# A change to a kernel

A Trainium2 kernel in Tile. Each change is traced through the code before it is run; then its result is given, and at the end why.

## The inputs

From the reference program:

~~~python
D_MODEL = 1024
BATCH = 1
SEQ = 512
DEPTH = 2
GRID_W = 64
CTX_LEN = 256
HEAD_DIM = 64
MIX_GROUP_WIDTH = D_MODEL // 2
ROPE_THETA = 10000.0
BLOCK_Q = 128
NORM_EPS = 1e-6
NEG_INF = -1e30
MLP_HIDDEN = 4 * D_MODEL
A_HEADS = MIX_GROUP_WIDTH // HEAD_DIM
A_KV_HEADS = A_HEADS // 4
B_HEADS = MIX_GROUP_WIDTH // HEAD_DIM
B_WIDTH = B_HEADS * HEAD_DIM
B_DECAY_LORA = 64
B_AAA_LORA = 64
B_GATE_LORA = 128
B_GN_EPS = 64e-5
B_IN = 3 * B_WIDTH + 2 * B_DECAY_LORA + 2 * B_AAA_LORA + B_GATE_LORA
C_HEADS = MIX_GROUP_WIDTH // HEAD_DIM
C_KV_HEADS = C_HEADS // 4
WINDOW = 128
D_HEAD_DIM = 64
D_HEADS = MIX_GROUP_WIDTH // D_HEAD_DIM
D_INNER = D_HEADS * D_HEAD_DIM
D_GROUPS = 2
D_STATE = 128
D_CONV = 5
D_XBC = D_INNER + 2 * D_GROUPS * D_STATE
CHUNK = 128
N_EVEN = (DEPTH + 1) // 2
N_ODD = DEPTH // 2
AB_SIZES = (A_HEADS * HEAD_DIM, A_KV_HEADS * HEAD_DIM, A_KV_HEADS * HEAD_DIM, B_IN)
AB_IN = sum(AB_SIZES)
CD_IN = sum(CD_SIZES)
F32 = jnp.float32
~~~

The reference program's inputs, by name, type and shape:

~~~text
x: float32 [1, 512, 1024]
c: float32 [1, 1024]
ctx: float32 [1, 256, 1024]
c_ctx: float32 [1024]
w_mod: float32 [2, 1024, 6144]
b_mod: float32 [2, 6144]
norm_mix: float32 [2, 1024]
norm_mlp: float32 [2, 1024]
w_out: float32 [2, 1024, 1024]
mlp_w1: float32 [2, 1024, 4096]
mlp_w2: float32 [2, 4096, 1024]
final_norm: float32 [1024]
ab_w_in: float32 [1, 1024, 2688]
a_q_norm: float32 [1, 64]
a_k_norm: float32 [1, 64]
b_mu_prev: float32 [1, 1920]
b_mu_next: float32 [1, 1920]
b_w0: float32 [1, 2, 512]
b_w2: float32 [1, 2, 64, 512]
b_a0: float32 [1, 2, 512]
b_a2: float32 [1, 2, 64, 512]
b_g2: float32 [1, 128, 512]
b_k_k: float32 [1, 512]
b_k_a: float32 [1, 512]
b_r_k: float32 [1, 8, 64]
b_ln_w: float32 [1, 512]
b_ln_b: float32 [1, 512]
cd_w_in: float32 [1, 1024, 2320]
c_sink: float32 [1, 8]
d_conv_w: float32 [1, 5, 1024]
d_conv_b: float32 [1, 1024]
d_dt_bias: float32 [1, 2, 8]
d_A_log: float32 [1, 2, 8]
d_D: float32 [1, 8]
d_norm_w: float32 [1, 512]
~~~

## The kernel

This version passes the check below. Parts that the changes do not touch are left out, as marked.

~~~python
import math
from contextlib import ExitStack
import numpy as np
import concourse.bass as bass
import concourse.tile as tile
from concourse import mybir
from concourse._compat import with_exitstack
F32 = mybir.dt.float32
F32R = mybir.dt.float32r
AF = mybir.ActivationFunctionType
ALU = mybir.AluOpType
AX = mybir.AxisListType
PSUM = bass.MemoryType.PSUM
DRAM = bass.MemoryType.DRAM
P = 128
D = 1024
KT = 8
NCTX = 256
NLAT = 512
NT = NCTX + NLAT
NTT = NT // P
MLPG = 8
EPS = 1e-6
GN_EPS = 64e-5
DECAY = math.exp(-0.5)
C = 32
NCH = NT // C
WINDOW = 128
CTX_SEG = (0, NCTX, 1)
LAT_SEG = (NCTX, NLAT, 0)
TILES = ((0, 1, 2, 3, 4, 5), (1, 0, 5, 4, 3, 2))
F1_ORDER = ["B0", "B1", "C0", "C1", "x0", "x1", "x2", "x3", "k", "v", "q0", "q1", "q2", "q3"]
CONV_INDEX = {n: i for i, n in enumerate(["x0", "x1", "x2", "x3", "B0", "B1", "C0", "C1"])}
F_ORDER = ["wd", "ad", "gd"] + [f"{n}{p}" for p in range(4) for n in "krv"]
F_INDEX = {n: i for i, n in enumerate(
    ["r0", "r1", "r2", "r3", "k0", "k1", "k2", "k3", "v0", "v1", "v2", "v3", "wd", "ad", "gd"])}
class Cols:
    def __init__(self):
        self.at, self.parts, self.n = {}, [], 0
    def add(self, name, a):
        a = np.asarray(a)
        a = a.reshape(P, -1)
        self.at[name] = (self.n, a.shape[1])
        self.parts.append(a)
        self.n += a.shape[1]
    def array(self):
        return np.ascontiguousarray(np.concatenate(self.parts, axis=1))
def feat(a):
    a = np.asarray(a)
    a = a.reshape(a.shape[:-1] + (a.shape[-1] // P, P))
    return np.moveaxis(a, -1, 0).reshape(P, -1)
def constants():
# ... lines 53 to 64 left out
    c.add("perm", perm)
    tok = np.arange(NLAT)
    inv = (f(10000.0) ** (-np.arange(16, dtype=f) / f(16))).astype(f)
    pos = np.where((d < 32)[:, None], (tok // 64)[None, :], (tok % 64)[None, :]).astype(f)
    ang = pos * inv[d % 16][:, None]
    c.add("cos", np.cos(ang).astype(f))
    c.add("sin", (np.sin(ang) * np.where(d % 32 < 16, -1, 1)[:, None]).astype(f))
    s = p % 32
# ... lines 73 to 91 left out
def constants_a():
    sm = np.ones((P, NT), np.float32)
    sm[:, ::C] = 0
    return sm
# ... lines 96 to 117 left out
    def rows(a):
        return np.broadcast_to(np.asarray(a).reshape(1, -1), (P, np.asarray(a).size))
# ... lines 120 to 124 left out
QPERM = np.concatenate([np.concatenate([np.arange(64) + 64 * h, np.arange(64) + 64 * (h + 4)]) for h in range(4)])
def tiles_k(w):
    k, n = w.shape
    return np.ascontiguousarray(w.reshape(k // P, P, n // P, P).transpose(2, 1, 0, 3).reshape(n // P, P, k))
# ... lines 129 to 156 left out
def tile_trunk(ctx: ExitStack, tc: tile.TileContext, t: dict, out, cc: Cols, pc: Cols):
    nc = tc.nc
    V, A, G, T = nc.vector, nc.scalar, nc.gpsimd, nc.tensor
    def pool(name, bufs=1, space=bass.MemoryType.SB, stack=ctx):
        return stack.enter_context(tc.tile_pool(name=name, bufs=bufs, space=space))
    cp = pool("const")
    wp = pool("weights")
    dr = pool("dram", 1, DRAM)
    cst = cp.tile([P, cc.n], F32, name="cst")
    par = cp.tile([P, pc.n], F32, name="par")
    nc.sync.dma_start(par, t["par"])
    nc.sync.dma_start(cst, t["const"])
    def K(name, a=0, n=None):
        s, w = cc.at[name]
        return cst[:, s + a:s + (w if n is None else a + n)]
    def Q(name, a=0, n=None):
        s, w = pc.at[name]
        return par[:, s + a:s + (w if n is None else a + n)]
    ident, ones = K("ident"), K("ones")
    banks = {}
    def psum_pool(name, stack, **tags):
        p = pool(name, 1, PSUM, stack)
        banks.clear()
        for tag, (bufs, n) in tags.items():
            banks[tag] = (p, bufs, n)
    def psum(tag, name):
        p, bufs, n = banks[tag]
        return p.tile([P, 512 * n], F32, tag=tag, name=u(name), bufs=bufs)
    uid = [0]
    def u(s):
        uid[0] += 1
        return f"{s}_{uid[0]}"
    def split(hi, lo, src, lo_eng=None):
        A.activation(out=hi, in_=src, func=AF.Copy)
        (lo_eng or V).tensor_tensor(out=lo, in0=src, in1=hi.bitcast(F32), op=ALU.subtract)
    def weight(src, lo_eng=None):
        raw = wp.tile([P, 1024], F32, tag="wraw", name=u("wraw"), bufs=3)
        nc.sync.dma_start(raw, src)
        hi = wp.tile([P, 1024], F32R, tag="whi", name=u("whi"), bufs=2)
        lo = wp.tile([P, 1024], F32R, tag="wlo", name=u("wlo"), bufs=2)
        split(hi, lo, raw, lo_eng)
        return hi, lo
    def cols2(seg):
        return slice(256 + seg[0], 256 + seg[0] + seg[1])
    def product(ps, w, wcol, xh, xl, ks, segs, first=True, last=True):
        wh, wl = w
        n = len(ks)
        for j, k in enumerate(ks):
            c = slice(wcol + 128 * j, wcol + 128 * (j + 1))
            for q, (a, b) in enumerate(((wh, xh), (wh, xl), (wl, xh))):
                for s in segs:
                    T.matmul(ps[:, cols2(s)], lhsT=a[:, c], rhs=b[:, k, s[0]:s[0] + s[1]],
                             start=first and j == 0 and q == 0, stop=last and j == n - 1 and q == 2)
    modp = pool("mod")
    modT = modp.tile([P, 2, 48, 2], F32, name="modT")
    cs = modp.tile([P, KT, 32], F32, name="cs")
    V.memset(cs, 0.0)
    csg = modp.tile([P, KT * 2], F32, name="csg")
    A.activation(out=csg, in_=Q("cv"), func=AF.Sigmoid)
    V.tensor_tensor(out=cs[:, :, 0:2], in0=Q("cv").rearrange("p (k v) -> p k v", v=2),
                    in1=csg.rearrange("p (k v) -> p k v", v=2), op=ALU.mult)
    def modulation(l, j):
        ps = psum("mod", "mod")
        for k in range(KT):
            for n in range(2):
                wm = wp.tile([P, 1024], F32, tag="wraw", name=u("wmod"), bufs=3)
# ... lines 223 to 228 left out
        rows = wp.tile([P, 1024], F32, tag="wraw", name=u("mrows"), bufs=3)[:, 0:512]
        V.tensor_copy(out=rows, in_=ps)
# ... lines 231 to 238 left out
    def steps(*gens):
        for g in gens:
            yield from g
    def advance(gen):
        next(gen, None)
    def norm_scale(l, which, wname):
        a = modp.tile([P, KT, 2], F32, name=u("nscale"))
        V.scalar_tensor_tensor(out=a, in0=modT[:, l, 8 * which:8 * which + 8, :], scalar=1.0,
                               in1=Q(wname, 8 * l, 8).unsqueeze(2).to_broadcast([P, KT, 2]),
                               op0=ALU.add, op1=ALU.mult)
        return a
    def mod(l, which, k, v):
        return modT[:, l, 8 * which + k, v:v + 1]
    epsb = cp.tile([P, 4], F32, name="epsb")
    for n, e in enumerate((EPS, 1e-12, GN_EPS, 0.0)):
        V.memset(epsb[:, n:n + 1], e)
    def rms_rows(np_, x, segs, bctag):
        t0, t1 = segs[0][0], segs[-1][0] + segs[-1][1]
        acc = np_.tile([P, NT], F32, tag="nacc", name=u("nacc"))
        for k in range(KT):
            sq = np_.tile([P, NT], F32, tag="nsq", name=u("nsq"), bufs=2)
# ... lines 260 to 268 left out
        r = np_.tile([P, NTT, 2], F32, tag="nr", name=u("nr"))
        rv = r[:, i0:i1, :].rearrange("p a b -> p (a b)")
        A.activation(out=rv, in_=pr[:, 2 * i0:2 * i1], func=AF.Sqrt, scale=1.0 / D, bias=epsb[:, 0:1])
        V.reciprocal(out=rv, in_=rv)
        dg = np_.tile([P, NTT, P], F32, tag="ndiag", name=u("ndiag"))
# ... lines 274 to 279 left out
    def norm_mod(np_, x, a, l, shift, hh, hl, segs, bctag):
        bc = rms_rows(np_, x, segs, bctag)
        t0, t1 = segs[0][0], segs[-1][0] + segs[-1][1]
        for k in range(KT):
            y = np_.tile([P, NT], F32, tag="ny", name=u("ny"), bufs=2)
            for s in segs:
                ts = slice(s[0], s[0] + s[1])
                V.scalar_tensor_tensor(out=y[:, ts], in0=x[:, k, ts], scalar=a[:, k, s[2]:s[2] + 1], in1=bc[:, cols2(s)],
                                       op0=ALU.mult, op1=ALU.mult)
                A.activation(out=hh[:, k, ts], in_=y[:, ts], func=AF.Identity, bias=mod(l, shift, k, s[2]))
                V.scalar_tensor_tensor(out=hl[:, k, ts], in0=y[:, ts], scalar=mod(l, shift, k, s[2]),
                                       in1=hh[:, k, ts].bitcast(F32), op0=ALU.add, op1=ALU.subtract)
    SEGS = (CTX_SEG, LAT_SEG)
    s0 = ctx.enter_context(ExitStack())
    qD = dr.tile([5, P, NT], F32, name="qD")
    vaD = dr.tile([P, NTT, P], F32, name="vaD")
    arD = [dr.tile([NTT, P, 4, 256], F32, name=f"arD{d}") for d in (0, 1)]
    kbD = [dr.tile([NTT, P, 4, 256], F32, name=f"kbD{d}") for d in (0, 1)]
    vD = dr.tile([NT, 512], F32, name="vD")
    g1D = dr.tile([4, P, NT], F32, name="g1D")
    g2D = dr.tile([4, P, NT], F32, name="g2D")
    oD = dr.tile([KT, P, NT], F32, name="oD")
    ttD = dr.tile([3, P, 1024], F32, name="ttD")
    rwp = pool("rwkv", stack=s0)
    DD = [rwp.tile([P, 4, NCH], F32, name=f"DD{d}") for d in (0, 1)]
    sq8 = rwp.tile([P, NTT, 8], F32, name="sq8")
    with ExitStack() as sa:
        psum_pool("psA", sa, w=(2, 2), l=(1, 2), s=(1, 1), mod=(1, 1))
        hp_ = pool("h", stack=sa)
        hh = hp_.tile([P, KT, NT], F32R, name="hh")
        hl = hp_.tile([P, KT, NT], F32R, name="hl")
        with ExitStack() as sx:
            xp = pool("x0", stack=sx)
            x0 = xp.tile([P, KT, NT], F32, name="x0")
# ... lines 314 to 319 left out
        lor = ap.tile([P, 3, 512], F32, name="lor")
        nc.scalar.dma_start(lor, t["lora"].rearrange("a p n -> p a n"))
        LORA = {"w2": lor[:, 0], "a2": lor[:, 1], "g2": lor[:, 2]}
        scan = ap.tile([P, NT], F32, name="scan")
        nc.scalar.dma_start(scan, t["scan"])
        muc = ap.tile([P, 15], F32, name="muc")
        V.tensor_tensor(out=muc, in0=Q("mup"), in1=Q("mun"), op=ALU.add)
        V.tensor_scalar(out=muc, in0=muc, scalar1=-1.0, scalar2=1.0, op0=ALU.mult, op1=ALU.add)
        kac = ap.tile([P, 4], F32, name="kac")
        V.tensor_scalar(out=kac, in0=Q("ka"), scalar1=-1.0, scalar2=1.0, op0=ALU.mult, op1=ALU.add)
        def project(n):
            w = weight(t["win0"][n])
            ps = psum("w", "win")
            product(ps, w, 0, hh, hl, range(KT), SEGS)
            advance(mods)
            return ps
        mods = steps(modulation(0, 1), modulation(0, 2))
        def shifted(n, name, bufs=2, tag=None):
            ps = project(n)
            i = F_INDEX[F_ORDER[n]]
            f = ap.tile([P, NT], F32, tag=tag or name, name=u(name), bufs=bufs)
            A.activation(out=f, in_=ps[:, 256:1024], func=AF.Identity, scale=muc[:, i:i + 1])
            for s in SEGS:
                a, b, o = s[0], s[0] + s[1], 256
                V.scalar_tensor_tensor(out=f[:, a + 1:b], in0=ps[:, o + a:o + b - 1], scalar=Q("mup", i, 1), in1=f[:, a + 1:b],
                                       op0=ALU.mult, op1=ALU.add)
                V.scalar_tensor_tensor(out=f[:, a:b - 1], in0=ps[:, o + a + 1:o + b], scalar=Q("mun", i, 1), in1=f[:, a:b - 1],
                                       op0=ALU.mult, op1=ALU.add)
            return f
        def token_sums(ps, c, sq):
            for i in range(NTT):
                T.matmul(ps[:, c + 2 * i:c + 2 * i + 2], lhsT=sq[:, P * i:P * i + P], rhs=K("blk2"), start=True, stop=True)
        def token_broadcast(r, name):
            e = temp("tbc").rearrange("p (i h e) -> p i h e", i=NTT, h=2)
            V.tensor_copy(out=e, in_=r.rearrange("p (i h) -> p i h", h=2).unsqueeze(3).to_broadcast([P, NTT, 2, 64]))
            ps = psum("l", name)
            for i in range(NTT):
                T.matmul(ps[:, 256 + P * i:256 + P * i + P], lhsT=e[:, i, :, :].rearrange("p h e -> p (h e)"), rhs=ident, start=True, stop=True)
            return ps
        wd = shifted(0, "wd", 1)
        A.activation(out=wd, in_=wd, func=AF.Tanh)
        ad = shifted(1, "ad", 1)
        gd = shifted(2, "gd", 1)
        A.activation(out=gd, in_=gd, func=AF.Sigmoid)
        abm = [None] * 3
        def temp(name):
            return ap.tile([P, NT], F32, tag="temp", name=u(name), bufs=3)
        def lora(wname, d, p, src):
            ps = psum("l", "lora")
            r = slice(64 * d, 64 * d + 64)
            for s in SEGS:
                T.matmul(ps[:, cols2(s)], lhsT=LORA[wname][r, P * p:P * p + P], rhs=src[r, s[0]:s[0] + s[1]], start=True, stop=True)
            return ps[:, 256:1024]
        def ch(x):
            return x.rearrange("p (c t) -> p c t", t=C)
        def pair(p):
# ... lines 376 to 380 left out
            kr = ap.tile([P, 12], F32, tag="kr", name=u("kr"), bufs=2)
            A.activation(out=kr, in_=kps[:, 0:12], func=AF.Sqrt, bias=epsb[:, 1:2])
            V.reciprocal(out=kr, in_=kr)
            kk = ap.tile([P, NT], F32, tag="kk", name=u("kk"), bufs=2)
# ... lines 385 to 395 left out
            for d in (0, 1):
                sg = ap.tile([P, NT], F32, tag="sg", name=u("sg"), bufs=2)
                A.activation(out=sg, in_=lora("w2", d, p, wd), func=AF.Sigmoid, bias=Q("w0", 4 * d + p, 1))
                a = ap.tile([P, NT], F32, tag="aa", name=u("aa"), bufs=2)
                A.activation(out=a, in_=lora("a2", d, p, ad), func=AF.Sigmoid, bias=Q("a0", 4 * d + p, 1))
                kd_ = ap.tile([P, NT], F32, tag="kd", name=u("kd"), bufs=2)
# ... lines 402 to 406 left out
                e = ap.tile([P, NCH, C + 1], F32, tag="e", name=u("e"), bufs=2)
                ei = ap.tile([P, NCH, C + 1], F32, tag="ei", name=u("ei"), bufs=2)
# ... lines 409 to 413 left out
                ar = ap.tile([P, NCH, 2, C], F32, tag="ar", name=u("ar"), bufs=2)
                kb = ap.tile([P, NCH, 2, C], F32, tag="kb", name=u("kb"), bufs=2)
# ... lines 416 to 431 left out
            rkb = ap.tile([P, P], F32, tag="rkb", name=u("rkb"), bufs=1)
# ... lines 433 to 446 left out
        def inverse(g):
            m = ap.tile([P, 32, 32], F32, tag="im", name=u("im"), bufs=1)
            V.transpose(m.rearrange("p a b -> p (a b)"), abm[g])
            n = ap.tile([P, 32, 32], F32, tag="in", name=u("in"), bufs=1)
            G.memset(n, 0.0)
            G.memset(n.rearrange("p a b -> p (a b)")[:, ::33], 1.0)
            tmp = ap.tile([P, 256], F32, tag="it", name=u("it"), bufs=1)
# ... lines 454 to 463 left out
        for p in range(4):
# ... lines 465 to 475 left out
            while c0 < NCH:
                g, at = divmod(NCH * p + c0, 32)
                n = min(32 - at, NCH - c0)
                if at == 0:
                    abm[g] = ap.tile([P, 32, 32], F32, tag="abm", name=u("abm"), bufs=2)
# ... lines 481 to 486 left out
        aps = psum("s", "qksum")
        kraw = temp("kraw")
        ps = project(15)
        A.activation(out=kraw, in_=ps[:, 256:1024], func=AF.Copy)
        sq = temp("sq")
        A.activation(out=sq, in_=ps[:, 256:1024], func=AF.Square)
        token_sums(aps, 0, sq)
        ps = project(16)
        vraw = temp("vraw")
        A.activation(out=vraw, in_=ps[:, 256:1024], func=AF.Copy)
        pv = psum("l", "vtok")
        for i in range(NTT):
            T.transpose(pv[:, 256 + P * i:256 + P * i + P], vraw[:, P * i:P * i + P], ident)
        vt = temp("vtok")
        A.activation(out=vt, in_=pv[:, 256:1024], func=AF.Copy)
        nc.scalar.dma_start(vaD.rearrange("p i c -> p (i c)"), vt)
        pq = ap.tile([P, 2, P], F32, name="pq")
        for n, nm in enumerate(("kn", "qn")):
            V.tensor_scalar(out=pq[:, n, :], in0=K("perm"), scalar1=Q(nm), scalar2=None, op0=ALU.mult)
        def rotary(dst, raw, n, nm):
            G.tensor_scalar(out=dst[:, 0:NCTX], in0=raw[:, 0:NCTX], scalar1=Q(nm), scalar2=None, op0=ALU.mult)
            pr = psum("l", "rot")[:, 0:512]
            T.matmul(pr, lhsT=pq[:, n, :], rhs=raw[:, NCTX:NT], start=True, stop=True)
            rs = temp("rs")[:, 0:NLAT]
            V.tensor_tensor(out=rs, in0=pr, in1=K("sin"), op=ALU.mult)
            V.scalar_tensor_tensor(out=dst[:, NCTX:NT], in0=raw[:, NCTX:NT], scalar=Q(nm), in1=K("cos"), op0=ALU.mult, op1=ALU.mult)
            V.tensor_tensor(out=dst[:, NCTX:NT], in0=dst[:, NCTX:NT], in1=rs, op=ALU.add)
        kf = ap.tile([P, NT], F32, tag="kk", name="kfa", bufs=2)
        rotary(kf, kraw, 0, "kn")
        for j in range(4):
            ps = project(17 + j)
            qraw = temp("qraw")
            A.activation(out=qraw, in_=ps[:, 256:1024], func=AF.Copy)
            sq = temp("sq")
            A.activation(out=sq, in_=ps[:, 256:1024], func=AF.Square)
            token_sums(aps, 12 * (j + 1), sq)
            qf = ap.tile([P, NT], F32, tag="fk", name=u("qfa"), bufs=2)
            rotary(qf, qraw, 1, "qn")
            nc.scalar.dma_start(qD[j], qf)
        rr = ap.tile([P, 60], F32, name="rr")
        A.activation(out=rr, in_=aps[:, 0:60], func=AF.Sqrt, scale=1.0 / 64, bias=epsb[:, 0:1])
        V.reciprocal(out=rr, in_=rr)
        bc = token_broadcast(rr[:, 0:12], "kbc")
        V.tensor_tensor(out=kf, in0=kf, in1=bc[:, 256:1024], op=ALU.mult)
        nc.scalar.dma_start(qD[4], kf)
        V.tensor_scalar(out=sq8.rearrange("p i (j h) -> p j i h", h=2),
                        in0=rr[:, 12:60].rearrange("p (j i h) -> p j i h", j=4, h=2), scalar1=0.125, scalar2=None, op0=ALU.mult)
        for _ in mods:
            pass
    with ExitStack() as sb:
        psum_pool("psB", sb, sc=(1, 2), pt=(1, 1), po=(1, 1), rw=(4, 1))
        bp = pool("b", stack=sb)
        qf = bp.tile([P, 4, NT], F32, name="qf")
        kf = bp.tile([P, NT], F32, name="kf")
        vtok = bp.tile([P, NTT, P], F32, name="vtok")
        for j in range(4):
            nc.sync.dma_start(qf[:, j, :], qD[j])
        nc.sync.dma_start(kf, qD[4])
        nc.sync.dma_start(vtok, vaD)
        tt = bp.tile([P, 3, 32, 32], F32, name="tt")
        for g in range(3):
            nc.sync.dma_start(tt[:, g].rearrange("p a b -> p (a b)"), ttD[g])
        vpre = [[bp.tile([P, 4, 4, 64], F32, name=f"vpre{d}{i}") for i in (0, 1)] for d in (0, 1)]
        for d in (0, 1):
            for i in (0, 1):
                G.memset(vpre[d][i], 0.0)
        yacc = bp.tile([P, NTT, 4, 2, 64], F32, name="yacc")
        seen = set()
        def fetch(d, i, w):
            ar = bp.tile([P, 4, 4, 2, C], F32, tag="ar", name=u("ar"), bufs=3)
            nc.sync.dma_start(ar.rearrange("p a c s t -> p (a c s t)"), arD[d][i].rearrange("q a c -> q (a c)"))
            kb = bp.tile([P, 4, 4, 2, C], F32, tag="kb", name=u("kb"), bufs=2)
            nc.sync.dma_start(kb.rearrange("p a c s t -> p (a c s t)"), kbD[d][i].rearrange("q a c -> q (a c)"))
            vp = vpre[d][w % 2]
            src = vD[P * i:P * i + P, :].rearrange("(c q) (a h e) -> h q c a e", q=C, a=4, h=2)
            for h in (0, 1):
                r = 32 * (2 * h + d)
                for a in range(4):
                    nc.sync.dma_start(vp[r:r + 32, :, a, :], src[h, :, :, a, :])
            return ar, kb, vp
        def zmat(d, ar, kb):
            z = bp.tile([P, 4, 4, P], F32, tag="z", name=u("z"), bufs=3)
            for a in range(4):
                ps = psum("rw", "z")
                for c in range(4):
                    for h in (0, 1):
                        r = slice(64 * h, 64 * h + 64)
                        l = kb[r, a, c].rearrange("p s t -> p (s t)")
                        T.matmul(ps[r, P * c:P * c + 64], lhsT=l, rhs=ar[r, a, c].rearrange("p s t -> p (s t)"),
                                 start=True, stop=True, tile_position=(64 * h, 64 * h))
                        T.matmul(ps[r, P * c + 64:P * c + P], lhsT=l, rhs=ident[r, 64 * h:64 * h + 64],
                                 start=True, stop=True, tile_position=(64 * h, 64 * h))
                V.tensor_tensor(out=z[:, a], in0=ps.rearrange("p (c n) -> p c n", n=P),
                                in1=K(f"zmask{d}").unsqueeze(1).to_broadcast([P, 4, P]), op=ALU.mult)
            return z
        def step(state, cl, ars, zs, vps, idx, nxt):
            px = psum("rw", "x")
            hd = [(a, d, h) for a in range(4) for d in (0, 1) for h in (0, 1)]
            if state is not None:
                for a, d, h in hd:
                    q, r = 2 * d + h, slice(64 * h, 64 * h + 64)
                    T.matmul(px[32 * q:32 * q + 32, 64 * a:64 * a + 64], lhsT=ars[d][r, a, cl[d], 1, :], rhs=state[r, d, a, :],
                             start=a == 0, stop=False, tile_position=(64 * h, 32 * q))
# ... lines 590 to 593 left out
            xs = bp.tile([P, 256], F32, tag="xs", name=u("xs"), bufs=2)
# ... lines 595 to 602 left out
            for d in (0, 1):
                x = bp.tile([P, 4, 64], F32, tag="vu", name=u("vu"), bufs=10)
# ... lines 605 to 614 left out
            new = bp.tile([P, 2, 4, 64], F32, tag="state", name=u("state"), bufs=5)
# ... lines 616 to 639 left out
        def finish(tiles):
            n = len(tiles)
            mean = bp.tile([P, NTT, 8], F32, tag="mean", name=u("mean"), bufs=1)
            var = bp.tile([P, NTT, 8], F32, tag="var", name=u("var"), bufs=1)
            for j, i in enumerate(tiles):
                y = yacc[:, i].rearrange("p a h e -> p (a h) e")
                V.tensor_reduce(out=mean[:, j, :], in_=y, op=ALU.add, axis=AX.X)
                V.tensor_scalar(out=mean[:, j, :], in0=mean[:, j, :], scalar1=1.0 / 64, scalar2=None, op0=ALU.mult)
                V.tensor_tensor(out=y, in0=y, in1=mean[:, j, :].unsqueeze(2).to_broadcast([P, 8, 64]), op=ALU.subtract)
                sq = bp.tile([P, 8, 64], F32, tag="ysq", name=u("ysq"), bufs=1)
                A.activation(out=sq, in_=y, func=AF.Square)
# ... lines 651 to 653 left out
            for j, i in enumerate(tiles):
# ... lines 655 to 659 left out
                gg = bp.tile([P, 2, 4, P], F32, tag="gg", name=u("gg"), bufs=1)
                nc.sync.dma_start(gg[:, 0], g1D[:, :, P * i:P * i + P].rearrange("a q c -> q a c"))
                nc.sync.dma_start(gg[:, 1], g2D[:, :, P * i:P * i + P].rearrange("a q c -> q a c"))
                o = bp.tile([P, 4, P], F32, tag="oy", name=u("oy"), bufs=1)
                V.tensor_tensor(out=o, in0=pt.rearrange("p (a c) -> p a c", c=P), in1=gg[:, 0], op=ALU.mult)
# ... lines 665 to 686 left out
                    for d in (0, 1):
                        hist[d][cl[d]] = (state, vu[d])
                    state = new
                for d in (0, 1):
                    outputs(d, il[d], ars[d], zs[d], hist[d])
                if w == 1:
                    finish((0, 1))
            finish((2, 3, 4, 5))
        def attend(qi, keys):
            kt0, kt1 = keys
            c0, c1 = 256 + P * kt0, 256 + P * kt1
            po = psum("po", "po")
            for g in (0, 1):
                r = slice(64 * g, 64 * g + 64)
                prob = []
                for j in range(4):
                    ps = psum("sc", "sc")
                    for s in SEGS:
                        if s[0] >= P * kt1:
                            continue
                        T.matmul(ps[:, cols2(s)], lhsT=qf[r, j, P * qi:P * qi + P], rhs=kf[r, s[0]:s[0] + s[1]], start=True, stop=True)
                    st = bp.tile([P, 4], F32, tag="st", name=u("st"), bufs=6)
                    V.tensor_reduce(out=st[:, 0:1], in_=ps[:, c0:c1], op=ALU.max, axis=AX.X)
                    sc = sq8[:, qi, 2 * j + g:2 * j + g + 1]
                    V.tensor_scalar(out=st[:, 1:2], in0=st[:, 0:1], scalar1=sc, scalar2=-1.0, op0=ALU.mult, op1=ALU.mult)
                    pr = bp.tile([P, NT], F32, tag="prob", name=u("prob"), bufs=5)
                    pv = pr[:, 0:c1 - c0]
                    A.activation(out=pv, in_=ps[:, c0:c1], func=AF.Exp, scale=sc, bias=st[:, 1:2], accum_out=st[:, 2:3])
                    V.reciprocal(out=st[:, 3:4], in_=st[:, 2:3])
                    V.tensor_scalar(out=pv, in0=pv, scalar1=st[:, 3:4], scalar2=None, op0=ALU.mult)
                    prob.append(pr)
                for kt in range(kt0, kt1):
                    pt = psum("pt", "pt")
                    for j in range(4):
                        T.transpose(pt[:, P * j:P * j + P], prob[j][:, P * (kt - kt0):P * (kt - kt0) + P], ident)
                    pts = bp.tile([P, 512], F32, tag="pts", name=u("pts"), bufs=3)
                    if kt % 2:
                        V.tensor_copy(out=pts, in_=pt)
                    else:
                        A.activation(out=pts, in_=pt, func=AF.Copy)
                    T.matmul(po[r, :], lhsT=vtok[:, kt, r], rhs=pts, start=kt == kt0, stop=kt == kt1 - 1, tile_position=(0, 64 * g))
            o = bp.tile([P, 4, P], F32, tag="oa", name=u("oa"), bufs=1)
            A.activation(out=o.rearrange("p a c -> p (a c)"), in_=po, func=AF.Copy)
            nc.scalar.dma_start(oD[0:4, :, P * qi:P * qi + P].rearrange("a q c -> q a c"), o)
        state_mixing()
        for qi in range(NTT):
            attend(qi, (0, 2) if qi < 2 else (0, NTT))
    s0.close()
    xlp = pool("xlat")
    xl = xlp.tile([P, KT, NLAT], F32, name="xl")
    xc = xlp.tile([P, KT, NCTX], F32, name="xc")
    def hpair(hp, name):
        return (hp.tile([P, KT, NT], F32R, tag="hh", name=u(name + "h")), hp.tile([P, KT, NT], F32R, tag="hl", name=u(name + "l")))
    class Stream:
        def __getitem__(self, ix):
            p, k, ts = ix
            if ts.start < NCTX:
                assert ts.stop <= NCTX
                return xc[p, k, ts]
            return xl[p, k, slice(ts.start - NCTX, ts.stop - NCTX)]
    x = Stream()
    def output_projection(l, x, segs, hh, hl):
        for m in range(KT):
            w = weight(t["wout"][l, m])
            ps = psum("w", "wout")
            product(ps, w, 0, hh, hl, range(KT), segs)
            for s in segs:
                xs = x[:, m, s[0]:s[0] + s[1]]
                V.scalar_tensor_tensor(out=xs, in0=ps[:, cols2(s)], scalar=mod(l, 2, m, s[2]), in1=xs, op0=ALU.mult, op1=ALU.add)
    def load_o(mp, segs, ks, hh, hl):
        t0, t1 = segs[0][0], segs[-1][0] + segs[-1][1]
        for k in ks:
            o = mp.tile([P, NT], F32, tag="oload", name=u("oload"), bufs=2)
            nc.sync.dma_start(o[:, t0:t1], oD[k][:, t0:t1])
            split(hh[:, k, t0:t1], hl[:, k, t0:t1], o[:, t0:t1])
    def mlp(mp, l, x, segs, hh, hl, side=iter(())):
        t0, t1 = segs[0][0], segs[-1][0] + segs[-1][1]
        ts = slice(t0, t1)
        for g in range(MLPG):
            dh = mp.tile([P, 4, NT], F32R, tag="dh", name=u("dh"), bufs=2)
            dl = mp.tile([P, 4, NT], F32R, tag="dl", name=u("dl"), bufs=2)
            for j in range(4):
                w = weight(t["w1"][l, 4 * g + j])
                advance(side)
                ps = psum("w", "m1")
                product(ps, w, 0, hh, hl, range(KT), segs)
                r = mp.tile([P, NT], F32, tag="relu", name=u("relu"), bufs=2)
                A.activation(out=r[:, ts], in_=ps[:, 256 + t0:256 + t1], func=AF.Relu)
                A.activation(out=r[:, ts], in_=r[:, ts], func=AF.Square)
                split(dh[:, j, ts], dl[:, j, ts], r[:, ts])
            for q in range(4):
                w = weight(t["w2"][l, g, q])
                for i in range(2):
# ... lines 780 to 782 left out
                    for s in segs:
                        xs = x[:, m, s[0]:s[0] + s[1]]
                        V.scalar_tensor_tensor(out=xs, in0=ps[:, cols2(s)], scalar=mod(l, 5, m, s[2]), in1=xs, op0=ALU.mult, op1=ALU.add)
    with ExitStack() as sc:
        psum_pool("psC", sc, w=(3, 2), s=(1, 1), mod=(1, 1))
        mp = pool("m0", stack=sc)
        xin = t["x"].rearrange("p (k n) -> p k n", k=KT)
        nc.sync.dma_start(xc, xin[:, :, 0:NCTX])
        nc.sync.dma_start(xl, xin[:, :, NCTX:NT])
        hh, hl = hpair(mp, "o")
        load_o(mp, SEGS, range(KT), hh, hl)
        output_projection(0, x, SEGS, hh, hl)
        hh, hl = hpair(mp, "h")
        norm_mod(mp, x, norm_scale(0, 4, "nmlp"), 0, 3, hh, hl, SEGS, "w")
        mods = steps(*(modulation(1, j) for j in range(3)))
        mlp(mp, 0, x, SEGS, hh, hl, mods)
        for _ in mods:
            pass
    LAT = (LAT_SEG,)
    sd = ctx.enter_context(ExitStack())
    kp = pool("l1keep", stack=sd)
    with ExitStack() as sh:
        psum_pool("psD", sh, w=(2, 2), l=(3, 1), s=(1, 1))
        sp = pool("l1", stack=sh)
        hh, hl = hpair(sp, "h")
        norm_mod(sp, x, norm_scale(1, 1, "nmix"), 1, 0, hh, hl, SEGS, "w")
        def temp(name):
            return sp.tile([P, NT], F32, tag="temp", name=u(name), bufs=4)
        dtw = sp.tile([P, KT * 16], F32, name="dtw")
        nc.sync.dma_start(dtw, t["windt"])
        dwh = sp.tile([P, KT * 16], F32R, name="dwh")
        dwl = sp.tile([P, KT * 16], F32R, name="dwl")
        split(dwh, dwl, dtw)
        ps = psum("w", "dt")
        for k in range(KT):
            for q, (a, b) in enumerate(((dwh, hh), (dwh, hl), (dwl, hh))):
                for s in SEGS:
                    T.matmul(ps[0:16, cols2(s)], lhsT=a[:, 16 * k:16 * k + 16], rhs=b[:, k, s[0]:s[0] + s[1]],
                             start=k == 0 and q == 0, stop=k == KT - 1 and q == 2)
        dr_ = temp("dtraw")
        V.tensor_copy(out=dr_[0:16], in_=ps[0:16, 256:1024])
        pt = psum("s", "dtT")
# ... lines 825 to 827 left out
        def small(name):
            return kp.tile(N6, F32, name=name)
        def rows6(name):
            return Q(name).unsqueeze(1).to_broadcast(N6)
        dt, w1, w2_, w3, dta, acs = (small(n) for n in ("dt", "sw1", "sw2", "sw3", "dta", "acs"))
        V.tensor_tensor(out=dt, in0=pt[:, 0:96].rearrange("p (i c) -> p i c", c=16), in1=rows6("dtb"), op=ALU.add)
        A.activation(out=w1, in_=dt, func=AF.Abs)
        A.activation(out=w1, in_=w1, func=AF.Exp, scale=-1.0)
        V.tensor_scalar(out=w2_, in0=w1, scalar1=2.0, scalar2=None, op0=ALU.add)
        V.reciprocal(out=w2_, in_=w2_)
        V.tensor_tensor(out=w1, in0=w1, in1=w2_, op=ALU.mult)
        V.tensor_tensor(out=w2_, in0=w1, in1=w1, op=ALU.mult)
        V.tensor_scalar(out=w3, in0=w2_, scalar1=2.0 / 17, scalar2=None, op0=ALU.mult)
        for n in (15, 13, 11, 9, 7, 5, 3):
            V.scalar_tensor_tensor(out=w3, in0=w3, scalar=2.0 / n, in1=w2_, op0=ALU.add, op1=ALU.mult)
        V.scalar_tensor_tensor(out=w3, in0=w3, scalar=2.0, in1=w1, op0=ALU.add, op1=ALU.mult)
        V.scalar_tensor_tensor(out=dt, in0=dt, scalar=0.0, in1=w3, op0=ALU.max, op1=ALU.add)
        am = sp.tile([P, 16], F32, name="am")
        A.activation(out=am, in_=Q("alog"), func=AF.Exp)
        V.tensor_scalar(out=am, in0=am, scalar1=-1.0, scalar2=None, op0=ALU.mult)
        V.tensor_tensor(out=dta, in0=dt, in1=am.unsqueeze(1).to_broadcast(N6), op=ALU.mult)
        pt = psum("s", "acs")
        flat = dta.rearrange("p i c -> p (i c)")
        for n, m in enumerate((K("upto"), K("from"), ones)):
            T.matmul(pt[:, 96 * n:96 * n + 96], lhsT=m, rhs=flat, start=True, stop=True)
        sums = pt[:, 0:288].rearrange("p (n i c) -> p n i c", n=3, c=16)
        for d in (0, 1):
            V.tensor_copy(out=acs[:, :, 8 * d:8 * d + 8], in_=sums[:, d, :, 8 * d:8 * d + 8])
        nacs, eacs, cdec, wst = (small(n) for n in ("nacs", "eacs", "cdec", "wst"))
        V.tensor_scalar(out=nacs, in0=acs, scalar1=-1.0, scalar2=None, op0=ALU.mult)
        A.activation(out=eacs, in_=acs, func=AF.Exp)
        A.activation(out=cdec, in_=sums[:, 2], func=AF.Exp)
        V.tensor_tensor(out=wst, in0=sums[:, 2], in1=acs, op=ALU.subtract)
        A.activation(out=wst, in_=wst, func=AF.Exp)
        V.tensor_tensor(out=wst, in0=wst, in1=dt, op=ALU.mult)
        def project(n, segs):
            w = weight(t["win1"][n])
            ps = psum("w", "win")
            product(ps, w, 0, hh, hl, range(KT), segs)
            return ps
        def conv(n, segs, dst):
            ps = project(n, segs)
            i = CONV_INDEX[F1_ORDER[n]]
            t0, t1 = segs[0][0], segs[-1][0] + segs[-1][1]
            f = temp("conv")
            A.activation(out=f[:, t0:t1], in_=ps[:, 256 + t0:256 + t1], func=AF.Identity, scale=Q("convw", 16 + i, 1), bias=Q("convb", i, 1))
            for s in segs:
                a, b = s[0], s[0] + s[1]
                for j in (0, 1, 3, 4):
                    lo, hi = max(a, a + 2 - j), min(b, b + 2 - j)
                    V.scalar_tensor_tensor(out=f[:, lo:hi], in0=ps[:, 256 + lo + j - 2:256 + hi + j - 2], scalar=Q("convw", 8 * j + i, 1),
                                           in1=f[:, lo:hi], op0=ALU.mult, op1=ALU.add)
            sg = temp("sig")
            A.activation(out=sg[:, t0:t1], in_=f[:, t0:t1], func=AF.Sigmoid)
            G.tensor_tensor(out=dst, in0=f[:, t0:t1], in1=sg[:, t0:t1], op=ALU.mult)
        def to_tokens(src, dst, i0=0):
            n = NTT - i0
            for j in range(0, n, 4):
                m = min(4, n - j)
                ps = psum("l", "tok")
                for i in range(m):
                    T.transpose(ps[:, P * i:P * i + P], src[:, P * (i0 + i + j):P * (i0 + i + j) + P], ident)
                A.activation(out=dst[:, j:j + m], in_=ps[:, 0:P * m].rearrange("p (i c) -> p i c", c=P), func=AF.Copy)
        Bf = kp.tile([P, 2, NT], F32, name="Bf")
        Cf = kp.tile([P, 2, NLAT], F32, name="Cf")
        Bt = kp.tile([P, NTT, 2, P], F32, name="Bt")
        xt = kp.tile([P, NTT, 4, P], F32, name="xt")
        for g in (0, 1):
            conv(g, SEGS, Bf[:, g])
            to_tokens(Bf[:, g], Bt[:, :, g])
        for g in (0, 1):
            conv(2 + g, LAT, Cf[:, g])
        for a in range(4):
            xf = temp("xf")
            conv(4 + a, SEGS, xf)
            to_tokens(xf, xt[:, :, a])
        qf1 = kp.tile([P, 4, NLAT], F32, name="qf1")
        kf1 = kp.tile([P, NT], F32, name="kf1")
        vt1 = kp.tile([P, NTT, P], F32, name="vt1")
        def rotary1(dst, ps):
            raw = temp("rraw")
            A.activation(out=raw[:, NCTX:NT], in_=ps[:, 512:1024], func=AF.Copy)
            pr = psum("l", "rot")
            T.matmul(pr, lhsT=K("perm"), rhs=raw[:, NCTX:NT], start=True, stop=True)
            rs = temp("rs")[:, 0:NLAT]
            V.tensor_tensor(out=rs, in0=pr, in1=K("sin"), op=ALU.mult)
            G.tensor_tensor(out=dst, in0=raw[:, NCTX:NT], in1=K("cos"), op=ALU.mult)
            G.tensor_tensor(out=dst, in0=dst, in1=rs, op=ALU.add)
        ps = project(8, SEGS)
        A.activation(out=kf1[:, 0:NCTX], in_=ps[:, 256:512], func=AF.Copy)
        rotary1(kf1[:, NCTX:NT], ps)
        ps = project(9, SEGS)
        vr = temp("vraw")
        A.activation(out=vr, in_=ps[:, 256:1024], func=AF.Copy)
        to_tokens(vr, vt1)
        for j in range(4):
            rotary1(qf1[:, j], project(10 + j, LAT))
        zs = kp.tile([P, 4, 512], F32, name="zs")
        pz = [psum("w", "z") for _ in range(2)]
        for n in range(4):
            wh, wl = weight(t["winz"][n])
            for i in range(4):
                ps = pz[i // 2][:, 512 * (i % 2):512 * (i % 2) + 512]
                ts = slice(NCTX + P * i, NCTX + P * i + P)
                for k in (2 * n, 2 * n + 1):
                    c = slice(512 * (k % 2), 512 * (k % 2) + 512)
                    for q, (a, b) in enumerate(((hh, wh), (hl, wh), (hh, wl))):
                        T.matmul(ps, lhsT=a[:, k, ts], rhs=b[:, c], start=k == 0 and q == 0, stop=k == KT - 1 and q == 2)
        for i in range(4):
            ps = pz[i // 2][:, 512 * (i % 2):512 * (i % 2) + 512]
            sg = temp("zsig")[:, 0:512]
            A.activation(out=sg, in_=ps, func=AF.Sigmoid)
            V.tensor_tensor(out=zs[:, i], in0=ps, in1=sg, op=ALU.mult)
    with ExitStack() as si:
        psum_pool("psE", si, sc=(1, 2), pt=(1, 1), po=(1, 1), ss=(4, 1))
        sp = pool("l1b", stack=si)
        hprev = [[None] * NTT for _ in (0, 1)]
        for d in (0, 1):
            h = None
            for n, i in enumerate(TILES[d]):
# ... lines 948 to 950 left out
                xw = sp.tile([P, 8, 64], F32, tag="xw", name=u("xw"), bufs=2)
# ... lines 952 to 954 left out
                for g in (0, 1):
                    T.matmul(ps[:, 256 * g:256 * g + 256], lhsT=Bt[:, i, g, :], rhs=xw[:, 4 * g:4 * g + 4, :], start=True, stop=True)
                new = sp.tile([P, 8, 64], F32, tag=f"hs{d}{n}", name=u("hs"), bufs=1)
                if h is None:
                    A.activation(out=new.rearrange("p h e -> p (h e)"), in_=ps, func=AF.Copy)
                else:
                    G.tensor_tensor(out=new, in0=h, in1=cdec[:, i, 8 * d:8 * d + 8].unsqueeze(2).to_broadcast([P, 8, 64]), op=ALU.mult)
                    V.tensor_tensor(out=new.rearrange("p h e -> p (h e)"), in0=new.rearrange("p h e -> p (h e)"), in1=ps, op=ALU.add)
                h = new
        for i in range(2, NTT):
            ts = slice(P * (i - 2), P * (i - 2) + P)
            pcb = psum("ss", "cb")
            for g in (0, 1):
                T.matmul(pcb[:, P * g:P * g + P], lhsT=Bf[:, g, P * i:P * i + P], rhs=Cf[:, g, ts], start=True, stop=True)
            cb = sp.tile([P, 2, P], F32, tag="cb", name=u("cb"), bufs=1)
            A.activation(out=cb.rearrange("p g c -> p (g c)"), in_=pcb[:, 0:256], func=AF.Copy)
            py = psum("ss", "yd")
            for g in (0, 1):
                ex = []
                for d in (0, 1):
                    pr = psum("ss", "seg")
                    e = sp.tile([P, 4, P], F32, tag="seg", name=u("seg"), bufs=3)
                    for j in range(4):
                        c = 8 * d + 4 * g + j
                        T.matmul(pr[:, P * j:P * j + P], lhsT=dta[:, i, c:c + 1].to_broadcast([P, P]), rhs=K("from" if d else "upto"), start=True, stop=True)
                        V.scalar_tensor_tensor(out=e[:, j], in0=pr[:, P * j:P * j + P], scalar=nacs[:, i, c:c + 1], in1=K(f"neg{d}"), op0=ALU.add, op1=ALU.add)
                    A.activation(out=e, in_=e, func=AF.Exp)
# ... lines 982 to 987 left out
                for j in range(4):
                    c = 4 * g + j
                    T.matmul(py[:, 64 * c:64 * c + 64], lhsT=ex[0][:, j], rhs=xt[:, i, c // 2, 64 * (c % 2):64 * (c % 2) + 64], start=True, stop=True)
            y = sp.tile([P, 8, 64], F32, tag="y", name=u("y"), bufs=2)
            V.tensor_tensor(out=y, in0=xt[:, i].rearrange("p a (h e) -> p (a h) e", e=64), in1=Q("dskip").unsqueeze(2).to_broadcast([P, 8, 64]), op=ALU.mult)
            yf = y.rearrange("p h e -> p (h e)")
            V.tensor_tensor(out=yf, in0=yf, in1=py, op=ALU.add)
            for d in (0, 1):
                po = psum("ss", "yo")
                for g in (0, 1):
                    T.matmul(po[:, 256 * g:256 * g + 256], lhsT=Cf[:, g, ts], rhs=hprev[d][i][:, 4 * g:4 * g + 4, :], start=True, stop=True)
                yo = sp.tile([P, 8, 64], F32, tag="yo", name=u("yo"), bufs=2)
                V.tensor_tensor(out=yo, in0=po.rearrange("p (h e) -> p h e", e=64), in1=eacs[:, i, 8 * d:8 * d + 8].unsqueeze(2).to_broadcast([P, 8, 64]), op=ALU.mult)
                G.tensor_tensor(out=yf, in0=yf, in1=yo.rearrange("p h e -> p (h e)"), op=ALU.add)
            V.tensor_tensor(out=yf, in0=yf, in1=zs[:, i - 2], op=ALU.mult)
            ss = sp.tile([P, 2], F32, tag="ss", name=u("ss"), bufs=2)
            for g in (0, 1):
                sq = sp.tile([P, 256], F32, tag="gsq", name=u("gsq"), bufs=1)
# ... lines 1006 to 1013 left out
            o = sp.tile([P, 4, P], F32, tag="oa", name=u("oy"), bufs=2)
            V.tensor_tensor(out=o, in0=pt.rearrange("p (a c) -> p a c", c=P), in1=Q("nw").unsqueeze(2).to_broadcast([P, 4, P]), op=ALU.mult)
            nc.scalar.dma_start(oD[4:8, :, P * i:P * i + P].rearrange("a q c -> q a c"), o)
        def attend1(qi):
            lo, hi = max(2, qi - 1), min(NTT, qi + 2)
            n = hi - lo
            kts = [0, 1] + list(range(lo, hi))
            po = psum("po", "po")
            for g in (0, 1):
                r = slice(64 * g, 64 * g + 64)
                prob = []
                for j in range(4):
                    hd = 4 * g + j
                    q = qf1[r, j, P * (qi - 2):P * (qi - 2) + P]
                    ps = psum("sc", "sc")
                    T.matmul(ps[:, 256:512], lhsT=q, rhs=kf1[r, 0:NCTX], start=True, stop=True)
                    T.matmul(ps[:, 512:512 + P * n], lhsT=q, rhs=kf1[r, P * lo:P * hi], start=True, stop=True)
                    for kt, m in ((qi - 1, "neg0"), (qi + 1, "neg1")):
                        if lo <= kt < hi:
                            blk = ps[:, 512 + P * (kt - lo):512 + P * (kt - lo) + P]
                            V.tensor_tensor(out=blk, in0=blk, in1=K(m), op=ALU.add)
                    st = sp.tile([P, 6], F32, tag="st", name=u("st"), bufs=6)
                    sv = ps[:, 256:512 + P * n]
                    V.tensor_reduce(out=st[:, 0:1], in_=sv, op=ALU.max, axis=AX.X)
                    V.tensor_scalar(out=st[:, 1:2], in0=st[:, 0:1], scalar1=0.125, scalar2=Q("sink", hd, 1), op0=ALU.mult, op1=ALU.max)
                    V.tensor_scalar(out=st[:, 1:2], in0=st[:, 1:2], scalar1=-1.0, scalar2=None, op0=ALU.mult)
                    pr = sp.tile([P, 640], F32, tag="prob", name=u("prob"), bufs=5)
                    pv = pr[:, 0:256 + P * n]
                    A.activation(out=pv, in_=sv, func=AF.Exp, scale=0.125, bias=st[:, 1:2], accum_out=st[:, 2:3])
# ... lines 1043 to 1047 left out
                for m, kt in enumerate(kts):
# ... lines 1049 to 1051 left out
                    pts = sp.tile([P, 512], F32, tag="pts", name=u("pts"), bufs=3)
                    if m % 2:
                        V.tensor_copy(out=pts, in_=pt)
                    else:
                        A.activation(out=pts, in_=pt, func=AF.Copy)
                    T.matmul(po[r, :], lhsT=vt1[:, kt, r], rhs=pts, start=m == 0, stop=m == len(kts) - 1, tile_position=(0, 64 * g))
            o = sp.tile([P, 4, P], F32, tag="oa", name=u("oa"), bufs=2)
            A.activation(out=o.rearrange("p a c -> p (a c)"), in_=po, func=AF.Copy)
            nc.scalar.dma_start(oD[0:4, :, P * qi:P * qi + P].rearrange("a q c -> q a c"), o)
        for qi in range(2, NTT):
            attend1(qi)
    sd.close()
    with ExitStack() as se:
        psum_pool("psF", se, w=(3, 2), s=(1, 1))
        mp = pool("m1", stack=se)
        hh, hl = hpair(mp, "o")
        load_o(mp, LAT, range(KT), hh, hl)
        output_projection(1, x, LAT, hh, hl)
        hh, hl = hpair(mp, "h")
        norm_mod(mp, x, norm_scale(1, 4, "nmlp"), 1, 3, hh, hl, LAT, "w")
        mlp(mp, 1, x, LAT, hh, hl)
        bc = rms_rows(mp, x, LAT, "w")
        for k in range(KT):
            V.scalar_tensor_tensor(out=xl[:, k], in0=xl[:, k], scalar=Q("fin", k, 1), in1=bc[:, 512:1024], op0=ALU.mult, op1=ALU.mult)
            nc.sync.dma_start(out[:, k, :], xl[:, k])
_INS = ("x", "const", "par", "scan", "lora", "wmod", "win0", "win1", "winz", "windt", "wout", "w1", "w2")
def kernel(**inputs):
    import concourse.bacc as bacc
    from concourse.bass_utils import run_bass_kernel_spmd
    packed = pack(inputs)
    nc = bacc.Bacc("TRN2", target_bir_lowering=False, num_devices=1)
    arrays, t = {}, {}
    for name in _INS:
        a = packed[name]
        arrays[f"in_{name}_dram"] = a
        t[name] = nc.dram_tensor(f"in_{name}_dram", a.shape, mybir.dt.from_np(a.dtype), kind="ExternalInput").ap()
    out = nc.dram_tensor("out_0_dram", (P, KT, NLAT), F32, kind="ExternalOutput").ap()
# ... lines 1089 to 1094 left out
~~~

## The check

Each version is built for the chip and then run in the instruction-level simulator with its race detector on. The run must end, and the outputs must be finite and agree with the reference within bounds. A version can fail by a data race, a semaphore race, a deadlock, NaN or inf, wrong values, a read of memory that it has not written, or a refusal by the build. The simulator fills memory that was never written with NaN and refuses most reads of bytes that still belong to an earlier tile. Tile gives a tile its slot at its first write; tiles of one tag take their slots in the order in which the code first writes them, while other ready work may be reordered; a deadlock over slots is found when the kernel is built. The race detector takes semaphore waits and drains, with what follows from them, as order. Queue order serves between TensorE's matmuls and transposes, except in the row-tile case below; on another engine it does not order a compute instruction's write after an earlier compute instruction's read, whatever the distance. It also counts as data races, when nothing orders them, two engines on one PSUM bank and 32-partition quadrant, reads included; two matmuls from different row tiles of one tiling mode into one bank and quadrant; and two Pool instructions in which different Q7 cores both read or both write the same 16 partitions, the cores being counted from each operand's start partition. A wait on an engine's compute instruction covers its earlier compute instructions. Most reads of SBUF or PSUM bytes last written under another tensor's name are refused, padding included.

## Change 1, to the kernel above

~~~diff
--- before.py
+++ after.py
@@ -28,6 +28,7 @@
 WINDOW = 128
 CTX_SEG = (0, NCTX, 1)
 LAT_SEG = (NCTX, NLAT, 0)
+HALVES = (slice(0, 64), slice(64, 128))
 TILES = ((0, 1, 2, 3, 4, 5), (1, 0, 5, 4, 3, 2))
 F1_ORDER = ["B0", "B1", "C0", "C1", "x0", "x1", "x2", "x3", "k", "v", "q0", "q1", "q2", "q3"]
 CONV_INDEX = {n: i for i, n in enumerate(["x0", "x1", "x2", "x3", "B0", "B1", "C0", "C1"])}
@@ -536,13 +537,15 @@
     with ExitStack() as sb:
         psum_pool("psB", sb, sc=(1, 2), pt=(1, 1), po=(1, 1), rw=(4, 1))
         bp = pool("b", stack=sb)
-        qf = bp.tile([P, 4, NT], F32, name="qf")
-        kf = bp.tile([P, NT], F32, name="kf")
+        kh = bp.tile([P, 2, NT], F32R, name="kh")
+        kl = bp.tile([P, 2, NT], F32R, name="kl")
         vtok = bp.tile([P, NTT, P], F32, name="vtok")
-        for j in range(4):
-            nc.sync.dma_start(qf[:, j, :], qD[j])
-        nc.sync.dma_start(kf, qD[4])
         nc.sync.dma_start(vtok, vaD)
+        for g in (0, 1):
+            kraw = wp.tile([P, 1024], F32, tag="wraw", name=u("kraw"), bufs=3)[:, 0:NT]
+            for o in HALVES:
+                nc.sync.dma_start(kraw[o], qD[4][HALVES[g]])
+            split(kh[:, g], kl[:, g], kraw)
         tt = bp.tile([P, 3, 32, 32], F32, name="tt")
         for g in range(3):
             nc.sync.dma_start(tt[:, g].rearrange("p a b -> p (a b)"), ttD[g])
@@ -696,15 +699,23 @@
             kt0, kt1 = keys
             c0, c1 = 256 + P * kt0, 256 + P * kt1
             po = psum("po", "po")
+            qr = wp.tile([P, 1024], F32, tag="wraw", name=u("qr"), bufs=3).rearrange("p (g j c) -> p g j c", g=2, j=4)
             for g in (0, 1):
-                r = slice(64 * g, 64 * g + 64)
+                for o in HALVES:
+                    nc.sync.dma_start(qr[o, g], qD[0:4, HALVES[g], P * qi:P * qi + P].rearrange("j q c -> q j c"))
+            qs = wp.tile([P, 1024], F32R, tag="whi", name=u("qs"), bufs=2).rearrange("p (g j c) -> p g j c", g=2, j=4)
+            A.activation(out=qs, in_=qr, func=AF.Copy)
+            V.tensor_tensor(out=qs[64:128], in0=qr[64:128], in1=qs[64:128].bitcast(F32), op=ALU.subtract)
+            for g in (0, 1):
+                r = HALVES[g]
                 prob = []
                 for j in range(4):
                     ps = psum("sc", "sc")
                     for s in SEGS:
                         if s[0] >= P * kt1:
                             continue
-                        T.matmul(ps[:, cols2(s)], lhsT=qf[r, j, P * qi:P * qi + P], rhs=kf[r, s[0]:s[0] + s[1]], start=True, stop=True)
+                        for m, kx in enumerate((kh, kl)):
+                            T.matmul(ps[:, cols2(s)], lhsT=qs[:, g, j, :], rhs=kx[:, g, s[0]:s[0] + s[1]], start=m == 0, stop=m == 1)
                     st = bp.tile([P, 4], F32, tag="st", name=u("st"), bufs=6)
                     V.tensor_reduce(out=st[:, 0:1], in_=ps[:, c0:c1], op=ALU.max, axis=AX.X)
                     sc = sq8[:, qi, 2 * j + g:2 * j + g + 1]
@@ -803,9 +814,11 @@
     kp = pool("l1keep", stack=sd)
     with ExitStack() as sh:
         psum_pool("psD", sh, w=(2, 2), l=(3, 1), s=(1, 1))
+        hp_ = pool("h1", stack=sh)
+        hh, hl = hpair(hp_, "h")
+        with ExitStack() as sn:
+            norm_mod(pool("n1", stack=sn), x, norm_scale(1, 1, "nmix"), 1, 0, hh, hl, SEGS, "w")
         sp = pool("l1", stack=sh)
-        hh, hl = hpair(sp, "h")
-        norm_mod(sp, x, norm_scale(1, 1, "nmix"), 1, 0, hh, hl, SEGS, "w")
         def temp(name):
             return sp.tile([P, NT], F32, tag="temp", name=u(name), bufs=4)
         dtw = sp.tile([P, KT * 16], F32, name="dtw")
@@ -901,8 +914,9 @@
             xf = temp("xf")
             conv(4 + a, SEGS, xf)
             to_tokens(xf, xt[:, :, a])
-        qf1 = kp.tile([P, 4, NLAT], F32, name="qf1")
-        kf1 = kp.tile([P, NT], F32, name="kf1")
+        q1 = kp.tile([P, 2, 4, NLAT], F32R, name="q1")
+        k1h = kp.tile([P, 2, NT], F32R, name="k1h")
+        k1l = kp.tile([P, 2, NT], F32R, name="k1l")
         vt1 = kp.tile([P, NTT, P], F32, name="vt1")
         def rotary1(dst, ps):
             raw = temp("rraw")
@@ -911,17 +925,28 @@
             T.matmul(pr, lhsT=K("perm"), rhs=raw[:, NCTX:NT], start=True, stop=True)
             rs = temp("rs")[:, 0:NLAT]
             V.tensor_tensor(out=rs, in0=pr, in1=K("sin"), op=ALU.mult)
-            G.tensor_tensor(out=dst, in0=raw[:, NCTX:NT], in1=K("cos"), op=ALU.mult)
+            V.tensor_tensor(out=dst, in0=raw[:, NCTX:NT], in1=K("cos"), op=ALU.mult)
             G.tensor_tensor(out=dst, in0=dst, in1=rs, op=ALU.add)
         ps = project(8, SEGS)
+        kf1 = temp("kf1")
         A.activation(out=kf1[:, 0:NCTX], in_=ps[:, 256:512], func=AF.Copy)
         rotary1(kf1[:, NCTX:NT], ps)
+        for g in (0, 1):
+            r = HALVES[g]
+            for o in HALVES:
+                A.activation(out=k1h[o, g], in_=kf1[r], func=AF.Copy)
+                V.tensor_tensor(out=k1l[o, g], in0=kf1[r], in1=k1h[r, g].bitcast(F32), op=ALU.subtract)
         ps = project(9, SEGS)
         vr = temp("vraw")
         A.activation(out=vr, in_=ps[:, 256:1024], func=AF.Copy)
         to_tokens(vr, vt1)
         for j in range(4):
-            rotary1(qf1[:, j], project(10 + j, LAT))
+            qf1 = temp("qf1")[:, 0:NLAT]
+            rotary1(qf1, project(10 + j, LAT))
+            for g in (0, 1):
+                r, o = HALVES[g], HALVES[1 - g]
+                A.activation(out=q1[r, g, j], in_=qf1[r], func=AF.Copy)
+                V.tensor_tensor(out=q1[o, g, j], in0=qf1[r], in1=q1[r, g, j].bitcast(F32), op=ALU.subtract)
         zs = kp.tile([P, 4, 512], F32, name="zs")
         pz = [psum("w", "z") for _ in range(2)]
         for n in range(4):
@@ -1024,10 +1049,11 @@
                 prob = []
                 for j in range(4):
                     hd = 4 * g + j
-                    q = qf1[r, j, P * (qi - 2):P * (qi - 2) + P]
+                    q = q1[:, g, j, P * (qi - 2):P * (qi - 2) + P]
                     ps = psum("sc", "sc")
-                    T.matmul(ps[:, 256:512], lhsT=q, rhs=kf1[r, 0:NCTX], start=True, stop=True)
-                    T.matmul(ps[:, 512:512 + P * n], lhsT=q, rhs=kf1[r, P * lo:P * hi], start=True, stop=True)
+                    for m, kx in enumerate((k1h, k1l)):
+                        T.matmul(ps[:, 256:512], lhsT=q, rhs=kx[:, g, 0:NCTX], start=m == 0, stop=m == 1)
+                        T.matmul(ps[:, 512:512 + P * n], lhsT=q, rhs=kx[:, g, P * lo:P * hi], start=m == 0, stop=m == 1)
                     for kt, m in ((qi - 1, "neg0"), (qi + 1, "neg1")):
                         if lo <= kt < hi:
                             blk = ps[:, 512 + P * (kt - lo):512 + P * (kt - lo) + P]
~~~

### Trace

1. The hunks, in order.
- Hunk 1 adds `HALVES`, partitions 0:64 and 64:128.
- Hunk 2 replaces `qf`, `kf` in pool `b` by `kh`, `kl` ([128, 2, 768] F32R), loaded through `kraw` (tag `wraw`, bufs 3) from `qD[4]` and split.
- Hunk 3 loads `qr` (tag `wraw`) per `attend` from `qD[0:4]`, builds `qs` (tag `whi`, bufs 2), and makes each score two matmuls into tag `sc`.
- Hunk 4 moves `hh`, `hl` to pool `h1` and the norm temporaries to the short-lived pool `n1`.
- Hunk 5 replaces `qf1`, `kf1` in `kp` by `q1`, `k1h`, `k1l` (F32R).
- Hunk 6 moves one multiply from GpSimd to VectorE, takes `kf1`, `qf1` from tag `temp` (bufs 4), and fills `k1h`, `k1l`, `q1` by partition halves.
- Hunk 7 makes each `attend1` score two accumulation groups of two matmuls.

2. `kraw`. For each g, `nc.sync.dma_start(kraw[o], qD[4][HALVES[g]])` fills both halves, columns 0:768, and `split` reads exactly `[:, 0:NT]`. `kh[:, g]` and `kl[:, g]` are written on all 128 partitions. Both DMAs are F32 to F32, so no cast is asked of the SP queue. Both inputs of the subtract start at partition 0. Nothing unwritten is read.

3. `qr` and `qs`. The view is 2 × 4 × 128 = 1024 columns. Four DMAs (g, o) each write [64, 4, 128], which covers the tile. The copy writes all of `qs`. The subtract reads `qr[64:128]` and `qs[64:128]`, both starting at partition 64, and leaves the low part there. With k duplicated on both halves, the matmul with `kh` gives qh·kh + ql·kh and the one with `kl` adds qh·kl + ql·kl: the full product. Slots: `qr` is released after the subtract, `qs` after the last score matmul of its `attend`; qi = 2 reuses the slot of qi = 0, whose matmuls do not wait on it. No cycle forms.

4. Groups in `attend`. `cols2(CTX_SEG)` is 256:512 (bank 0), `cols2(LAT_SEG)` is 512:1024 (bank 1). Each group runs start then stop before the next begins, each in its own bank. For qi = 0, 1, `256 >= P * 2` skips the latent segment and the reads cover 256:512 only. Correct accumulation here.

5. Groups in `attend1`. Order: m = 0 into 256:512, m = 0 into 512:512+128n, then m = 1 into each. Could the second start clear the first group's bits? The Trainium skill, "PSUM — Partial Sum Buffer", states that a first matmul clears the bits of only the bank holding its output. The groups sit in banks 0 and 1. For qi = 2, n = 2; qi = 3, n = 3, ending at column 896; qi = 5, n = 2. All stay inside bank 1, so the interleave is harmless.

6. Hunk 4. `hh`, `hl` live in `h1` until `sh` closes; `n1` closes after `norm_mod`, and `sp` opens afterwards. `norm_scale` allocates in `modp`, which stays open. No tile of `n1` is read later.

7. Space. Pool `b`: `qf` + `kf` took 12288 + 3072 = 15360 bytes per partition; `kh` + `kl` take 12288, a drop. Pool `kp`: 8192 + 3072 = 11264 becomes 16384 + 6144 + 6144 = 28672, growth of 17408. In phase D the norm tiles (`nacc` 3072, `nsq` 6144, `ndiag` 3072, `ny` 6144) leave `sp`, about 18432, which offsets it after `n1` closes. In phase E the 48 KiB `hh`/`hl` pair is gone. The totals depend on `cc.n` and `pc.n`, whose lines are left out, so no sum is formed.

8. `temp` slots. Tag order from `project(8)`: `kf1` is written first, then `rraw`, `rs`: three live of four. `vraw` takes the fourth. For j = 0, `qf1` is requested first but first written after `rraw` and `rs`; three are live together, and `kf1`, earlier `rraw`, `rs` release on instructions that precede them. The same holds for j = 3. No slot deadlock.

9. `q1`. For g = 0: the copy writes `q1[0:64, 0, j]`; the subtract reads `qf1[0:64]` and `q1[0:64, 0, j]`, both from partition 0, and writes `q1[64:128, 0, j]`. For g = 1 both inputs start at 64 and the output goes to 0:64. Each read follows its writer, and the two inputs share a start partition. The output sits on another half than the inputs; the Trainium skill, "VectorE: DVE Perf Modes", lists the back end's refusal only for SBUF inputs that differ in start partition. Both halves of `q1[:, g, j]` end up written.

10. `k1h`, `k1l`, run by hand.
`A.activation(out=k1h[o, g], in_=kf1[r], func=AF.Copy)`
`V.tensor_tensor(out=k1l[o, g], in0=kf1[r], in1=k1h[r, g].bitcast(F32), op=ALU.subtract)`
- g = 0, r = 0:64, o = 0:64: writes `k1h[0:64, 0]`, reads `k1h[0:64, 0]`. Written.
- g = 0, o = 64:128: writes `k1h[64:128, 0]`, reads `k1h[0:64, 0]`. Written on the previous trip.
- g = 1, r = 64:128, o = 0:64: writes `k1h[0:64, 1]`, reads `k1h[64:128, 1]`. Who has written those bytes? Only the trip o = 64:128 of g = 1 writes them, and it comes next in program order. The g = 0 trips wrote columns 0:768 of the free axis; this read covers columns 768:1536 on partitions 64:128.
- g = 1, o = 64:128: writes `k1h[64:128, 1]`, then reads it. Written.
On the third trip the subtract therefore reads 64 partitions × 3072 bytes of `k1h` that no instruction has written under that name. Tile tracks dependencies in trace order, so the later copy is ordered after this read as write-after-read, and the fault arises on every schedule.

11. What those bytes hold. Pool `kp` opens after `s0.close()` and after phase C's pool `m0` closed, directly behind `xl`/`xc`. Pool `m0` held `hh`, `hl` (49152 bytes), `dh`, `dl` and more, all written on 128 partitions, and phases A and B used the same region before. `k1h` lies roughly 45 to 50 KiB into `kp`, so the bytes most probably were last written under another tensor's name, and the check refuses such a read. Were they untouched, they would hold the simulator's NaN fill.

12. The moved multiply. `V.tensor_tensor(out=dst, in0=raw[:, NCTX:NT], in1=K("cos"))` has two SBUF inputs from partition 0; the GpSimd add that follows reads `dst` and `rs`, both VectorE outputs, under Tile's semaphores. Legal and ordered.

13. Weighing. Steps 2 to 9 and 12 close. Build refusal remains possible on space or on the partition-shifted outputs, but no printed line forces it. The fault of step 10 is certain: `k1h[64:128, 1]` is read one trip before its writer. The forecast is a refused read of memory not written under that name, met in layer 1 right after `rotary1(kf1...)`.

Verdict before the run: it reads memory that it has not written, or goes out of bounds (chance of passing: 3 in 100).

### Result

The version read memory that it had not written, or went out of bounds.

~~~text
RuntimeError: Attempt to read data for sbuf tensor k1h_13221 (id: 1062) accessed memory that's potentially conflicting with
  - oload_941_7776 (line 770, id: 639)
  - oload_942_7780 (line 770, id: 640)
~~~

## Trying a fix

Step 10 already found this fault: the message's `k1h_13221` is the tile whose upper half for g = 1 the third trip reads before its copy. Its two `oload` names, given with line 770, are the earlier tiles whose names those bytes carry. A repair must finish both `k1h` copies of a group before either subtract.

~~~diff
--- before.py
+++ after.py
@@ -936,4 +936,5 @@
             for o in HALVES:
                 A.activation(out=k1h[o, g], in_=kf1[r], func=AF.Copy)
+            for o in HALVES:
                 V.tensor_tensor(out=k1l[o, g], in0=kf1[r], in1=k1h[r, g].bitcast(F32), op=ALU.subtract)
         ps = project(9, SEGS)
~~~

With both copies of a group traced first, each subtract reads `k1h[r, g]` after its writer, and both its inputs still start on one partition. Shapes, tiles and tags are unchanged, so space stays as built; `kf1` keeps its last reader. The fills of `q1` already write before they read. What remains is a fault after this point that the refusal hid, in `attend1` or in the accuracy of the split scores; none shows in the printed lines. Chance of passing: 90 in 100.

The patched version passed the check.

The run confirms that both subtracts of each group now read written bytes of `k1h`, and that nothing behind them fails; the patched version was not run on a chip. The patch cures the fault and gives up no part of the change. The statement before the patch that a repair "must finish both `k1h` copies of a group before either subtract" is too strong: only the copy into `k1h[r, g]` has to precede them.

## Why change 1 failed

The deciding rule is that a read must follow its writer in program order. The check refuses most reads of memory not written under that name, this subtract's among them, and Tile orders the later copy after the read, so no schedule helps. Before the change `kf1` was one F32 tile, filled in two column ranges on all 128 partitions before any score read it.

A chip would be harmed too, by the code (not run): `k1l[0:64, 1]` would be k minus stale data, and it enters every g = 1 score in `attend1`.

The trace in hindsight. Step 10 decided it by running the four (g, o) trips. Step 11 rested on a guess at addresses ("roughly 45 to 50 KiB into `kp`"), which depends on `N6`, whose line is left out; the message bears out its reading that earlier tiles of `m0` held the bytes, namely `oload`, which step 11 did not name. Step 7 formed no total because of left-out lines. The patched version passed, so neither space nor the partition-shifted outputs of step 9 raise a build refusal. The trace named no second fault, and the run showed none.

To carry over. When a loop writes one partition half per trip and reads a fixed half of the same tile, run every trip and check that the half being read was written before the read, earlier on that trip, on an earlier one or ahead of the loop.
